# A change to a kernel

A Trainium2 kernel in Tile. Each change is traced through the code before it is run; then its result is given, and at the end why.

## The inputs

From the reference program:

~~~python
D_MODEL = 1024
BATCH = 1
SEQ = 512
DEPTH = 2
CTX_LEN = 256
GRID_W = 64
N_MOD = 6
RMS_EPS = 1e-6
NEG_INF = -1e30
D_POOL = D_MODEL // 2
POOL_WINDOWS = (2, 4, 8, 16)
D_POOL_GROUP = D_POOL // len(POOL_WINDOWS)
NA_HEAD_DIM = 64
D_NA = D_MODEL - D_POOL
NA_HEADS = D_NA // NA_HEAD_DIM
WIN_R = 8
WIN_C = 16
D_IN_EVEN = D_POOL + 3 * D_NA
RW_HEAD = 64
RW_HEADS = D_MODEL // RW_HEAD
DECAY_LORA = 64
AAA_LORA = 64
GATE_LORA = 128
GN_EPS = 64e-5
D_FF = 4 * D_MODEL
DEPTH_2 = 1
MLA_HEADS = 8
MLA_NOPE = 64
MLA_ROPE = 32
MLA_V = 64
MLA_Q_LORA = 512
MLA_KV_LORA = 256
DIL_HEADS = 8
DIL_HEAD_DIM = 64
DIL_PATTERNS = ((128, 1), (512, 4), (2048, 16))
DIL_WIDTH = DIL_HEADS * DIL_HEAD_DIM
MIX_WIDTH = MLA_HEADS * MLA_V + DIL_WIDTH
IN_COLS = MLA_Q_LORA + MLA_KV_LORA + MLA_ROPE + 3 * DIL_WIDTH
D_FF_2 = 2816
CONV_WIDTH = 3
ROPE_THETA = 10000.0
EPS = 1e-6
Q_BLOCK = 128
NEG_INF_2 = -1e30
_drawn_inputs = setup_inputs
def setup_inputs(seed=0):
    out = dict(first_inputs(seed))
    for name, value in second_inputs(seed + 1).items():
        if name != "x":
            out[name + "_2"] = value
    return out
def setup_inputs(seed=0):
    import zlib
    import numpy as np
    out = dict(_drawn_inputs(seed))
    spreads = {}
    factors = {'ev_rpb': 8.0,
     'rw_w1': 8.0,
     'rw_w2': 8.0,
     'rw_a0': 4.463,
     'rw_a1': 5.624,
     'rw_a2': 5.61,
     'rw_kk': 3.672,
     'rw_lnb': 8.0,
     'b_ada_2': 3.474,
     'g_mix_norm_2': 8.0,
     'g_q_lat_2': 8.0,
     'g_kv_lat_2': 8.0,
     'g_mla_q_nope_2': 8.0,
     'g_mla_q_pe_2': 8.0,
     'g_mla_k_nope_2': 8.0,
     'g_mla_k_pe_2': 8.0,
     'g_dil_q_2': 8.0,
     'g_dil_k_2': 8.0,
     'g_ffn_norm_2': 4.488,
     'b_conv_2': 8.0}
    for name, (base, spread) in spreads.items():
        noise = np.random.default_rng([zlib.crc32(name.encode()), seed]).standard_normal(out[name].shape)
        drawn = base * np.exp(spread * noise) if base else spread * noise
        out[name] = jnp.asarray(drawn.astype(out[name].dtype))
    for name, factor in factors.items():
        out[name] = (out[name] * factor).astype(out[name].dtype)
    return out
~~~

## The kernel

This version passes the check below. Parts that the changes do not touch are left out, as marked.

~~~python
import itertools
import math
from contextlib import ExitStack
import numpy as np
import concourse.bass as bass
import concourse.tile as tile
from concourse import mybir
F32 = mybir.dt.float32
F32R = mybir.dt.float32r
BF16 = mybir.dt.bfloat16
I32 = mybir.dt.int32
AF = mybir.ActivationFunctionType
ALU = mybir.AluOpType
AX = mybir.AxisListType
PSUM = bass.MemoryType.PSUM
DRAM = bass.MemoryType.DRAM
NX, NC_, D = 512, 256, 1024
NT = NX + NC_
NEG = -1e30
WSTART = (0, 8, 24, 32)
CH = 64
def _units(w, kb, cw):
    k, m = w.shape
    assert k == kb * 128 and m % cw == 0
    a = w.reshape(kb, 128, m // cw, cw).transpose(2, 1, 0, 3)
    return np.ascontiguousarray(a).reshape(m // cw, 128, kb * cw)
def _ada_units(w):
    a = w.reshape(2, 4, 128, 24, 256).transpose(3, 0, 2, 1, 4)
    return np.ascontiguousarray(a).reshape(24, 2, 128, 1024)
def _colv(v):
    return np.ascontiguousarray(np.asarray(v, np.float32).reshape(-1, 128).T)
COLS = {}
# ... lines 33 to 46 left out
NCOLS = _cols_layout()
CST = {}
def _consts():
# ... lines 50 to 67 left out
        tt = np.arange(64)
# ... lines 69 to 80 left out
    blk = np.concatenate([strict, incl], 1)
    parts["mscan"] = np.concatenate([blk, blk], 0)
    parts["mdiag"] = np.tile(strict[:32, :32], (4, 1))
# ... lines 84 to 110 left out
CST_ARR = _consts()
# ... lines 112 to 130 left out
    def put(name, arr):
        o, n = COLS[name]
        assert arr.shape == (128, n), (name, arr.shape)
        cols[:, o:o + n] = arr
# ... lines 135 to 209 left out
class Split:
    def __init__(self, pool, groups, tag="h", kb=8):
        self.t = {}
        for g, v, n, o in groups:
            self.t[g] = [pool.tile([128, kb, n], F32R, name=f"{tag}_{g}{p}", tag=f"{tag}_{g}{p}") for p in ("hi", "lo")]
    def tok(self, part, g):
        return self.t[g[0]][part][:, :, g[3] % NX:g[3] % NX + g[2]]
    def __call__(self, k, g):
        return [self.t[g[0]][p][:, k, g[3] % NX:g[3] % NX + g[2]] for p in (0, 1)]
class Prog:
    def __init__(self, tc, ins, out, dbg=None, stages=(0, 1, 2)):
        self.tc, self.nc, self.i, self.out, self.dbg = tc, tc.nc, ins, out, dbg
        self.stages = stages
        self.side = None
    def tap(self, name, ap):
        if self.dbg is not None and name in self.dbg:
            self.nc.sync.dma_start(self.dbg[name], ap)
    def col(self, name, j=0, n=1):
        o, k = COLS[name]
        return self.cols[:, o + j:o + j + n]
    def cst(self, name):
        o, n = CST[name]
        return self.cstt[:, o:o + n]
    def pt(self, tag, shape=(128, 512)):
        return self.psp[tag].tile(list(shape), F32, name=tag, tag=tag)
    def wload(self, src, n, queue=None):
        raw = self.wrp.tile([128, 2048], F32, name="wr", tag="wr")
        (queue or self.nc.sync).dma_start(raw[:, :n], src)
        return raw
    def wsplit(self, src, n=2048, eng=None):
        nc = self.nc
        raw = self.wload(src, n)
        hi = self.wsp.tile([128, 2048], F32R, name="wh", tag="wh")
        lo = self.wsp.tile([128, 2048], F32R, name="wl", tag="wl")
        nc.scalar.copy(hi[:, :n], raw[:, :n])
        (eng or nc.vector).tensor_tensor(lo[:, :n], raw[:, :n], hi[:, :n], ALU.subtract)
        return hi, lo
    def mm3(self, out, lhs, rhs, first=True, last=True):
        mm = self.nc.tensor.matmul
        mm(out, lhs[0], rhs[0], start=first, stop=False)
        mm(out, lhs[0], rhs[1], start=False, stop=False)
        return mm(out, lhs[1], rhs[0], start=False, stop=last)
    def split_sb(self, hi, lo, src):
        self.nc.scalar.copy(hi, src)
        self.nc.vector.tensor_tensor(lo, src, hi, ALU.subtract)
    def rsqrt_small(self, v, n, g=""):
        nc = self.nc
        r = self.small.tile([128, n], F32, name="rs_r", tag=f"rs_r{g}")
        t = self.small.tile([128, n], F32, name="rs_t", tag=f"rs_t{g}")
        nc.scalar.activation(t, v, AF.Sqrt)
        nc.vector.reciprocal(r, t)
        nc.vector.tensor_tensor(t, r, r, ALU.mult)
        nc.vector.tensor_tensor(t, t, v, ALU.mult)
        nc.vector.tensor_scalar(t, t, -0.5, 1.5, ALU.mult, ALU.add)
        nc.vector.tensor_tensor(r, r, t, ALU.mult)
        return r
    def bcast(self, r, n, bc=None, ng=1, rb=None):
        nc = self.nc
        nt = n // 128
        rb = rb or self.tmp.tile([128, 4, 128], F32, name="rb", tag="t")
        nc.vector.tensor_copy(rb[:, :nt, :].rearrange("p t (g k) -> p t g k", g=ng),
                              r.rearrange("p (t g) -> p t g", g=ng).unsqueeze(3).to_broadcast([128, nt, ng, 128 // ng]))
        bc = self.pt("st") if bc is None else bc
        for tt in range(nt):
            nc.tensor.matmul(bc[:, tt * 128:(tt + 1) * 128], rb[:, tt, :], self.cst("ident"), start=True, stop=True)
        return bc
    def norms(self):
        self.bp = self.tc.alloc_tile_pool(name=self.uniq("bp"), bufs=3, side="right")
    def uniq(self, name):
        self.nuniq = getattr(self, "nuniq", 0) + 1
        return f"{name}{self.nuniq}"
    def gt(self, g, tag="t", bufs=None):
        return self.bp.tile([128, 256], F32, name=tag, tag=f"{tag}{g}", bufs=bufs)
    def rms_bc(self, blocks, g, eps=1e-6):
        nc = self.nc
        ps = self.pt(f"s{g}")
# ... lines 286 to 291 left out
        for tt in range(2):
            nc.tensor.transpose(ps[:, 256 + tt * 128:384 + tt * 128], acc[:, tt * 128:(tt + 1) * 128], self.cst("ident"))
        v = self.small.tile([128, 2], F32, name="rms_v", tag=f"rms_v{g}")
# ... lines 295 to 297 left out
        return self.bcast(r, 256, ps, rb=self.gt(g).rearrange("p (t k) -> p t k", t=2))
    def modulate(self, blocks, g, bc, acol, scol, hi, lo, f32=None):
        nc = self.nc
        for i, b in enumerate(blocks):
# ... lines 302 to 310 left out
            nc.vector.scalar_tensor_tensor(lo[:, i, :], t, scol(i), hi[:, i, :], ALU.add, ALU.subtract)
    def residual(self, xs, ys, g, bc, gcol):
        nc = self.nc
        for i, (x, y) in enumerate(zip(xs, ys)):
            t = self.gt(g)
            nc.vector.scalar_tensor_tensor(t, y, gcol(i), bc[:, :256], ALU.mult, ALU.mult)
            nc.vector.tensor_tensor(x, x, t, ALU.add)
    def ada_vec(self, wname, bname, vecs, cgs, mod):
# ... lines 319 to 321 left out
        for cg in cgs:
            acc = [self.adap.tile([128, 256], F32, name=f"acc{v}", tag=f"acc{v}", bufs=self.ada_bufs) for v in range(nv)]
            for kq in range(4):
                raw = self.adap.tile([128, 2, 256], F32, name="adaw", tag="adaw", bufs=2)
# ... lines 326 to 338 left out
    def ada_step(self, acc, w, s, first, dve):
# ... lines 340 to 347 left out
        else:
            t = self.adap.tile([128, 256], F32, name="adat", tag="adat", bufs=3)
            nc.scalar.activation(t, w, AF.Copy, scale=s)
            nc.gpsimd.tensor_tensor(acc, acc, t, ALU.add)
    def ada_pool(self, bufs):
        self.ada_bufs = bufs
        self.adap = self.tc.alloc_tile_pool(name=self.uniq("adap"), bufs=2, side="right")
    def ada_sum(self, cg, acc, bname, mod):
        nc = self.nc
        nv = len(acc)
        ps = self.pt(self.adatag)
        for v in range(nv):
            for m in range(2):
                nc.tensor.transpose(ps[:, (m * nv + v) * 128:(m * nv + v + 1) * 128], acc[v][:, m * 128:(m + 1) * 128], self.cst("ident"))
        t = self.small.tile([128, 4], F32, name="ada_t", tag="ada_t")
        nc.vector.tensor_reduce(t[:, :2 * nv], ps[:, :256 * nv].rearrange("p (a b) -> p a b", b=128), AX.X, ALU.add)
        self.ada_bias(t, cg, nv, bname, mod)
    def ada_bias(self, ps, cg, nv, bname, mod):
        self.nc.vector.tensor_tensor(
            mod[:, cg * 2:(cg + 1) * 2, :], ps[:, :2 * nv].rearrange("p (a b) -> p a b", b=nv),
            self.col(bname, cg * 2, 2).unsqueeze(2).to_broadcast([128, 2, nv]), ALU.add)
    def pump(self, bi):
        if self.side is not None:
            with self.tc.issue_after(bi.ins):
                if next(self.side, 0) == 0:
                    self.side = None
    def drain(self):
        if self.side is not None:
            for _ in self.side:
                pass
            self.side = None
    def ada_first(self, act, mod):
# ... lines 380 to 385 left out
        for cg in range(8):
            if cg == 3:
                self.load_x()
            raws.append(room[cg] if cg < 6 else self.wrp.tile([128, 2048], F32, name="wr", tag="wr"))
            nc.sync.dma_start(raws[-1].rearrange("p (h c) -> p h c", h=2), self.i["ada0"][cg].rearrange("h p c -> p h c"))
        nc.sync.dma_start(self.x, self.i["xT"])
        sums = {}
        for cg in range(8):
# ... lines 394 to 404 left out
            acc = [self.adap.tile([128, 256], F32, name="acc", tag=f"acc{cg}{v}", bufs=1) for v in range(2)]
# ... lines 406 to 410 left out
    def run(self):
        tc, nc = self.tc, self.nc
        with ExitStack() as ctx:
            E = ctx.enter_context
            self.const = E(tc.tile_pool(name="const", bufs=1))
            self.small = E(tc.tile_pool(name="small", bufs=3))
# ... lines 417 to 420 left out
            self.dram = E(tc.tile_pool(name="dram", bufs=1, space=DRAM))
            self.cols = c.tile([128, NCOLS], F32, name="cols")
            nc.sync.dma_start(self.cols, self.i["cols"])
            self.cstt = c.tile([128, 128 + 4 + 6 + 64], F32, name="cst")
            nc.gpsimd.dma_start(self.cstt, self.i["cst"][:, :202])
            self.silu = c.tile([128, 3, 8], F32, name="silu")
            nc.scalar.activation(self.silu, self.cols[:, 0:24].rearrange("p (v k) -> p v k", v=3), AF.Silu)
            self.mod = [c.tile([128, 48, 2], F32, name="mod0"), c.tile([128, 48, 2], F32, name="mod1"),
                        c.tile([128, 48, 1], F32, name="mod2")]
# ... lines 430 to 432 left out
    def load_x(self):
        self.xp = self.tc.alloc_tile_pool(name=self.uniq("xp"), bufs=1, side="right")
        self.x = self.xp.tile([128, 8, NX], F32, name="x")
        self.ctx = self.xp.tile([128, 8, NC_], F32, name="ctx")
        self.nc.sync.dma_start(self.ctx, self.i["cT"])
    def psum(self, **bufs):
        for p in reversed(list(self.psp.values())):
            p.release()
        self.psp = {t: self.tc.alloc_tile_pool(name="ps_" + t, bufs=b, space=PSUM) for t, b in bufs.items()}
    def wpools(self, ctx, nr=2, ns=2):
        self.wrp = ctx.enter_context(self.tc.tile_pool(name="wrp", bufs=nr))
        if ns:
            self.wsp = ctx.enter_context(self.tc.tile_pool(name="wsp", bufs=ns))
    def vecs01(self):
        return self.silu[:, 0:2, :].rearrange("p v k -> p k v")
    def groups(self):
        return (("c", 1, NC_, NX), ("x", 0, NX, 0))
    def halves(self, groups):
        return tuple((g, v, 256, o + h) for g, v, n, o in groups for h in range(0, n, 256))
    def stream(self, g):
        _, v, n, o = g
        return [self.ctx[:, i, :] if v else self.x[:, i, o:o + n] for i in range(8)]
    def pair_order(self, a, fine):
        first, rest = fine[0], fine[1:]
        if len(fine) == 2:
            return [(a, fine[0]), (a + 1, fine[0]), (a, fine[1]), (a + 1, fine[1])]
        return [(a, first), (a + 1, first)] + [(u, g) for u in (a, a + 1) for g in rest]
    def ngcol(self, layer, i):
        return lambda j: self.col("ng", (layer * 4 + i) * 8 + j)
    def make_cols(self, layer, gname, part, idx, add1):
        nc = self.nc
        mod = self.mod[layer]
        nv = mod.shape[2]
        t = self.const.tile([128, 8, nv], F32, name=f"mc{layer}_{part}_{idx}")
        g = gname.unsqueeze(2).to_broadcast([128, 8, nv])
        m = mod[:, part * 8:(part + 1) * 8, :]
        if add1:
            nc.vector.scalar_tensor_tensor(t, m, 1.0, g, ALU.add, ALU.mult)
        else:
            nc.vector.tensor_tensor(t, m, g, ALU.mult)
        return t
    def layer0(self):
        tc, nc = self.tc, self.nc
        with ExitStack() as ctx:
            E = ctx.enter_context
            self.wpools(ctx)
            act = E(tc.tile_pool(name="l0act", bufs=1))
            ap = tc.alloc_tile_pool(name="l0att", bufs=1)
            kv = tc.alloc_tile_pool(name="l0kv", bufs=1)
# ... lines 482 to 498 left out
            yp = tc.alloc_tile_pool(name="l0y", bufs=1, side="right")
            y = yp.tile([128, 8, NT], F32, name="y", tag="y")
# ... lines 501 to 521 left out
        def finish(g):
            gi, v = fine.index(g), g[1]
            if g[0] not in h:
                h[g[0]] = Split(act, [q for q in groups if q[0] == g[0]])
            hs = h[g[0]]
            self.modulate(self.stream(g), gi, bcs.pop(g), lambda i: A2[:, i, v:v + 1],
                          lambda i: self.mod[layer][:, 24 + i, v:v + 1], hs.tok(0, g), hs.tok(1, g))
# ... lines 529 to 548 left out
    def mlp(self, layer, h, y, groups):
# ... lines 550 to 555 left out
        with ExitStack() as ctx:
            hp = ctx.enter_context(tc.tile_pool(name="hid", bufs=3))
            tp = ctx.enter_context(tc.tile_pool(name="hidt", bufs=2))
            fine = self.halves(groups)
            for j in range(8):
                fs = [[hp.tile([128, 2, nt], F32R, name=f) for f in ("fh", "fl")] for u in range(2)]
                w = {}
                for u, g in self.pair_order(0, fine) if j == 0 else [(u, g) for u in range(2) for g in groups]:
# ... lines 564 to 566 left out
                    for m in range(2):
# ... lines 568 to 573 left out
                        r = tp.tile([128, 512], F32, name="relu")
# ... lines 575 to 606 left out
    def even_mixer(self, act, ap, kv, h):
        tc, nc = self.tc, self.nc
        vd = self.dram.tile([NX, 512], F32, name="v_rows")
        ahl = [ap.tile([128, 4, NT], F32R, name=n) for n in ("a_hi", "a_lo")]
        qP = kv.tile([128, 4, NT], F32, name="qP")
        kT = kv.tile([128, 4, NT], F32, name="kT")
        vctx = kv.tile([128, 2, 512], F32, name="vctx")
        groups = self.groups()
        def cols(ps, w, m, g):
            _, v, n, o = g
            for k in range(8):
                s = slice(k * 256 + m * 128, k * 256 + (m + 1) * 128)
                bi = self.mm3(ps[:, :n], (w[0][:, s], w[1][:, s]), h(k, g), k == 0, k == 7)
            return bi
# ... lines 621 to 634 left out
        with ExitStack() as ctx:
            E = ctx.enter_context
            p1 = E(tc.tile_pool(name="ev1", bufs=2))
            p2 = E(tc.tile_pool(name="ev2", bufs=2))
            pp = E(tc.tile_pool(name="ev", bufs=1))
            po = pp.tile([128, 4, NT], F32, name="po")
            poolw = pp.tile([128, 512], F32, name="poolw", bufs=1)
            nc.gpsimd.dma_start(poolw, self.i["poolw"])
            for u in (6, 7):
                w = self.wsplit(self.i["evin"][u])
                c0 = (u - 6) * 256
                for tt in range(6):
# ... lines 647 to 653 left out
                    if tt < 4:
                        vs = p1.tile([128, 256], F32, name="vs", tag="psum_w")
# ... lines 656 to 675 left out
            def pooling():
                for u in (0, 1):
                    w = self.wsplit(self.i["evin"][u])
                    for m in range(2):
                        pss = [self.pt("mm") for g in groups]
                        for k in range(8):
                            s = slice(k * 256 + m * 128, k * 256 + (m + 1) * 128)
                            for ps, g in zip(pss, groups):
                                self.mm3(ps[:, :g[2]], (w[0][:, s], w[1][:, s]), h(k, g), k == 0, k == 7)
                            yield
                        for ps, g in zip(pss, groups):
                            self.pool_group(p1, u * 2 + m, ps, g[2], g[3], poolw, po)
# ... lines 688 to 702 left out
    def pool_group(self, p2, gi, ps, n, o, poolw, po):
        nc = self.nc
        W = n + 16
        up = p2.tile([128, NX + 16], F32, name="up", tag="up", bufs=1)
# ... lines 707 to 710 left out
        for i in range(gi + 1):
            nxt = p2.tile([128, NX + 16], F32, name="psum_w", tag="psum_w")
# ... lines 713 to 716 left out
        t = p2.tile([128, NX + 16], F32, name="pool_t", tag="psum_w")
# ... lines 718 to 722 left out
        ps = self.pt("st")
        nc.tensor.matmul(ps[:, :n], poolw[:, gi * 128:(gi + 1) * 128], t[:, :n], start=True, stop=True)
        nc.scalar.activation(po[:, gi, o:o + n], ps[:, :n], AF.Copy, scale=self.col("psc", gi))
    def attend(self, p2, qt, b, qP, kT, vd, vctx, chi, clo):
        nc = self.nc
        O = self.pt("st")
        if b is not None:
            ws = WSTART[b]
            vwin = p2.tile([128, 2, 512], F32, name="vwin", tag="vwin")
            for r in range(8):
                nc.sync.dma_start(vwin[(r % 4) * 32:(r % 4) * 32 + 32, r // 4, :], vd[r * 64 + ws:r * 64 + ws + 32, :])
        for hb in range(4):
            if b is not None:
                nab = p2.tile([128, 2, 256], F32, name="nab", tag="nab")
                nc.sync.dma_start(nab, self.i["nab"][b][:, hb * 512:(hb + 1) * 512].rearrange("p (h k) -> p h k", h=2))
            es = []
            for hh in range(2):
                r = slice(hh * 64, hh * 64 + 64)
                S = self.pt("a")
                e = p2.tile([128, 512], F32, name="e", tag="e", bufs=3)
                m = p2.tile([128, 4], F32, name="m", tag="m", bufs=4)
# ... lines 744 to 776 left out
    def pv(self, pool, out, es, vs):
# ... lines 778 to 780 left out
        for e in es:
# ... lines 782 to 784 left out
            pT = pool.tile([128, 512], F32, name="pT", tag="pT", bufs=3)
# ... lines 786 to 791 left out
    def layer1(self, bcs):
        tc, nc = self.tc, self.nc
        dt = lambda n, shape: self.dram.tile(shape, F32, name=n)
        self.b0, self.b1 = dt("b0", [16, 128, NT]), dt("b1", [16, 128, NT])
# ... lines 796 to 800 left out
        with ExitStack() as ctx:
            E = ctx.enter_context
            with ExitStack() as ctx2:
                self.wpools(ctx2)
                A1 = self.make_cols(1, self.col("ng", 32, 8), 1, 0, True)
                self.features(ctx2, A1, bcs)
                nc.sync.dma_start(xd, self.x)
                self.xp.release()
            self.psum(a=3, f=1, b0=1, b1=1, y=2)
            with ExitStack() as ctx2:
                self.scan(ctx2)
            self.psum(mm=4, s0=1, s1=1, s2=1, b=1)
            self.adatag = "b"
        self.xp = tc.alloc_tile_pool(name="xp", bufs=1)
        self.x = self.xp.tile([128, 8, NX], F32, name="x")
        nc.sync.dma_start(self.x, xd)
        gr = (("x", 0, NX, 0),)
        with ExitStack() as ctx:
            E = ctx.enter_context
            self.wpools(ctx)
            self.norms()
            act = E(tc.tile_pool(name="l1act", bufs=1))
            zp = E(tc.tile_pool(name="l1z", bufs=3))
            cat = Split(act, gr, "cat")
            y = act.tile([128, 8, NX], F32, name="y")
            for i in range(8):
                z = zp.tile([128, NX], F32, name="z")
# ... lines 828 to 836 left out
    def features(self, ctx, A1, bcs):
        tc, nc = self.tc, self.nc
        E = ctx.enter_context
        hp = E(tc.tile_pool(name="l1h", bufs=1))
        hx, hc = hp.tile([128, 8, NX + 2], F32, name="hx"), hp.tile([128, 8, NC_ + 2], F32, name="hc")
        xx, xc = hp.tile([128, 8, NX], F32, name="xx"), hp.tile([128, 8, NC_], F32, name="xc")
# ... lines 843 to 859 left out
        self.psum(mm=4, st=3, a=1)
        self.tmp = E(tc.tile_pool(name="tmp", bufs=3))
        hp = E(tc.tile_pool(name="l1m", bufs=1))
        p2 = E(tc.tile_pool(name="l1f", bufs=2))
        def mix(j, groups):
            hi = hp.tile([128, 8, NT], F32R, name="mixh", tag="mixh")
            lo = hp.tile([128, 8, NT], F32R, name="mixl", tag="mixl")
            for i in range(8):
                for g, v, n, o in groups:
                    h, d = (hc, xc) if g == "c" else (hx, xx)
                    t = self.tmp.tile([128, 512], F32, name="mix_t", tag="t")
                    nc.vector.scalar_tensor_tensor(t[:, :n], d[:, i, :], self.col("mu", j * 8 + i), h[:, i, 1:n + 1], ALU.mult, ALU.add)
                    self.split_sb(hi[:, i, o:o + n], lo[:, i, o:o + n], t[:, :n])
            return hi, lo
        both, xo = self.groups(), (("x", 0, NX, 0),)
        def lora(j, u, groups, evac):
            hi, lo = mix(j, groups)
            w = self.wsplit(self.i["lora1"][u], 1024)
            for g, v, n, o in groups:
                ps = self.pt("mm")
                for k in range(8):
                    s = slice(k * 128, (k + 1) * 128)
                    self.mm3(ps[:, :n], (w[0][:, s], w[1][:, s]), (hi[:, k, o:o + n], lo[:, k, o:o + n]), k == 0, k == 7)
                evac(g, n, ps)
        def evac_dir(dst, func):
            def f(g, n, ps):
                o = 0 if g == "c" else NC_
                nc.scalar.activation(dst[0:64, o:o + n], ps[0:64, :n], func)
                nc.scalar.activation(dst[64:128, o:o + n][:, ::-1], ps[64:128, :n], func)
            return f
        def split(t, n):
            hi, lo = (hp.tile([128, NT], F32R, name=k, tag=k) for k in ("lr_hi", "lr_lo"))
            self.split_sb(hi[:, :n], lo[:, :n], t[:, :n])
            return hi, lo
        def lora2(wname, t, bias, dst, sigmoid):
            hi, lo = split(t, NT)
            w = self.wsplit(self.i[wname])
            for h in range(16):
                s = slice(h * 128, (h + 1) * 128)
                u = p2.tile([128, NT], F32, name="lr_out", tag=("kblk", "kkblk", "rev")[h % 3])
# ... lines 900 to 906 left out
        hw = hp.tile([128, 2, 16], F32, name="hw")
        nc.vector.tensor_scalar(hw[:, 0, :], self.col("w0", 0, 16), 0.5, None, ALU.mult)
        nc.vector.tensor_scalar(hw[:, 1, :], self.col("a0", 0, 16), 0.5, None, ALU.mult)
        cmat = hp.tile([128, 128], F32, name="cmat")
        o, n = CST["cmat"]
        nc.gpsimd.dma_start(cmat, self.i["cst"][:, o:o + n])
        def hidden():
            return p2.tile([128, NT], F32, name="lr", tag="rev")
# ... lines 915 to 921 left out
        def evac_g(g, n, ps):
            nc.scalar.activation(t[:, :NX], ps, AF.Tanh, scale=0.5)
            nc.vector.tensor_scalar(t[:, :NX], t[:, :NX], 0.5, 0.5, ALU.mult, ALU.add)
# ... lines 925 to 927 left out
        for b in range(8):
# ... lines 929 to 931 left out
            u = p2.tile([128, NT], F32, name="g_out", tag=("kblk", "kkblk", "rev")[b % 3])
            nc.scalar.copy(u[:, :NX], ps)
            nc.sync.dma_start(self.gd[s, :], u[:, :NX])
        def rev(src, n, b, fwd, bwd):
            r = p2.tile([128, NT], F32, name="rev", tag="rev")
            if n == NT:
                nc.gpsimd.tensor_copy(r[:, 0:NC_][:, ::-1], src[:, 0:NC_])
                nc.gpsimd.tensor_copy(r[:, NC_:NT][:, ::-1], src[:, NC_:NT])
            else:
                nc.gpsimd.tensor_copy(r[:, 0:n][:, ::-1], src)
            nc.sync.dma_start(fwd[2 * b:2 * b + 2, 0:64, :], src)
            nc.sync.dma_start(bwd[2 * b:2 * b + 2, 64:128, :], r[:, :n])
# ... lines 944 to 956 left out
        def evac_k(b, pss):
            t = p2.tile([128, NT], F32, name="kblk", tag="kblk")
            kk = p2.tile([128, NT], F32, name="kkblk", tag="kkblk")
            kc = self.col("kk", b)
            ss = self.pt("st")
            for i, (ps, o, n) in enumerate(((pss[0], 0, NC_), (pss[1], NC_, NX))):
                nc.scalar.copy(t[:, o:o + n], ps[:, :n])
                sq = self.tmp.tile([128, 512], F32, name="sq", tag="t")
# ... lines 965 to 968 left out
            v = self.small.tile([128, 12], F32, name="kkv", tag="kkv")
# ... lines 970 to 977 left out
        def evac_v(b, pss):
            t = p2.tile([128, NT], F32, name="vblk", tag="kblk")
# ... lines 980 to 982 left out
            r = p2.tile([128, NT], F32, name="rev", tag="rev")
            nc.gpsimd.tensor_copy(r[:, 0:NC_][:, ::-1], t[:, 0:NC_])
            nc.gpsimd.tensor_copy(r[:, NC_:NT][:, ::-1], t[:, NC_:NT])
            for d, src in enumerate((t, r)):
                vt = p2.tile([128, 6, 128], F32, name="vtb", tag="kkblk")
# ... lines 988 to 994 left out
        def evac_r(b, pss):
            t = p2.tile([128, NT], F32, name="rblk", tag="kblk")
            nc.scalar.copy(t[:, :NX], pss[0])
            rev(t[:, :NX], NX, b, self.rd, self.rd)
        proj(0, "wr", xo, evac_r)
    def scan(self, ctx):
        tc, nc = self.tc, self.nc
        E = ctx.enter_context
        self.tmp = E(tc.tile_pool(name="tmp", bufs=3))
        cp = E(tc.tile_pool(name="sc_c", bufs=1))
        fp = E(tc.tile_pool(name="sc_f", bufs=1))
        f2 = E(tc.tile_pool(name="sc_f2", bufs=2))
        hp = E(tc.tile_pool(name="sc_h", bufs=4))
        sp = E(tc.tile_pool(name="sc_s", bufs=1))
        s2 = E(tc.tile_pool(name="sc_s2", bufs=2))
        zp = E(tc.tile_pool(name="sc_z", bufs=2))
        def const(name):
            o, n = CST[name]
            t = cp.tile([128, n], F32, name="c_" + name)
            nc.gpsimd.dma_start(t, self.i["cst"][:, o:o + n])
            return t
        mscan, mdiag = const("mscan"), const("mdiag")
        mreset = cp.tile([128, NT], BF16, name="mreset")
        nc.vector.memset(mreset, 1.0)
        nc.vector.memset(mreset[:, ::CH], 0.0)
        P = cp.tile([128, NT // CH, 1 + CH], F32, name="P")
        nc.vector.memset(P[:, :, 0:1], 1.0)
        T = cp.tile([128, 24, 64], F32, name="T")
        for q in (0, 2):
            nc.gpsimd.memset(T[q * 32:q * 32 + 32, :, 32:64], 0.0)
        al = cp.tile([128, 2, 16], F32, name="al")
        be = cp.tile([128, 2, 16], F32, name="be")
        ka = self.col("ka", 0, 16)
        for slot in range(2):
            rb, rk_ = (slice(0, 64), slice(64, 128)) if slot == 0 else (slice(64, 128), slice(0, 64))
            nc.vector.memset(al[rb, slot, :], -0.5)
            nc.vector.memset(be[rb, slot, :], -0.5)
            nc.vector.tensor_scalar(al[rk_, slot, :], ka[rk_], 0.5, None, ALU.mult)
            nc.vector.tensor_scalar(be[rk_, slot, :], ka[rk_], -0.5, 1.0, ALU.mult, ALU.add)
        for blk in range(8):
            self.scan_block(blk, mscan, mreset, mdiag, P, T, al, be, fp, f2, hp, sp, s2, zp)
    def scan_block(self, blk, mscan, mreset, mdiag, P, T, al, be, fp, f2, hp, sp, s2, zp):
        nc = self.nc
        C0 = math.exp(-0.5)
        NP = NT // CH
        ident = self.cst("ident")
        rows = slice(blk * 128, (blk + 1) * 128)
        cb = f"b{blk % 2}"
        Ld = sp.tile([128, 32, 64], F32, name="Ld", tag="Ld", bufs=2)
        nc.gpsimd.memset(Ld[:, 24:, :], 0.0)
        vb = f2.tile([128, NX], F32, name="vb", tag="vb", bufs=3)
        nc.sync.dma_start(vb, self.vd[rows, :])
        rk = f2.tile([128, 2, 64], F32, name="rk", tag="rk")
        nc.gpsimd.tensor_copy(rk, self.col("rk", blk * 2, 2).unsqueeze(2).to_broadcast([128, 2, 64]))
        dr = (slice(0, 64), slice(64, 128))
        PC = s2.tile([128, 2, NP], F32, name="PC", tag="PC", bufs=3)
        heads = []
        for hd in range(2):
            h = blk * 2 + hd
            def load(name, n, src):
                t = fp.tile([128, n], F32, name=name, tag=name)
                nc.sync.dma_start(t, src[h])
                return t
            base0, base1, rd = load("base0", NT, self.b0), load("base1", NT, self.b1), load("rdup", NX, self.rd)
            s, ta = load("sg", NT, self.sd), load("ta", NT, self.td)
            cs = fp.tile([128, NT], F32, name="cs", tag="cs")
# ... lines 1061 to 1065 left out
            f0 = fp.tile([128, NT], F32, name="f0", tag="sg")
# ... lines 1067 to 1071 left out
            for g in range(3):
                t = fp.tile([128, 4, 2, CH], F32, name="bk", tag="bk", bufs=6)
# ... lines 1074 to 1078 left out
            for g in range(3):
                G = hp.tile([128, 7 if g else 4, 4, CH], F32, name="G", tag=f"G{g > 0}", bufs=12 if g else 5)
                gs = slice(g * 256, (g + 1) * 256)
                for d, kk in enumerate((base0, base1)):
                    nc.vector.tensor_tensor(G[dr[d], d], v3(kk[dr[d], gs]), P[dr[d], g * 4:(g + 1) * 4, :CH], ALU.mult)
                if g:
                    nc.vector.tensor_tensor(G[:, 6], v3(rd[:, (g - 1) * 256:g * 256]), P[:, g * 4:(g + 1) * 4, 1:], ALU.mult)
                Gs.append(G)
            pr = fp.tile([128, NX], F32, name="prod", tag="cs")
            nc.vector.tensor_tensor(pr[0:64, :], rd[0:64, :], ta[0:64, NC_:], ALU.mult)
            nc.vector.tensor_tensor(pr[64:128, :][:, ::-1], rd[64:128, :], f0[64:128, NC_:], ALU.mult)
            bon = self.pt("f")
            vr = slice(hd * 64, hd * 64 + 64)
            nc.tensor.matmul(bon[vr, :], rk[:, hd, :], pr, start=True, stop=True)
            nc.vector.tensor_tensor(vb[vr, :], vb[vr, :], bon[vr, :], ALU.mult)
            heads.append((Gs, bk))
        def products(g, hd):
            Gs, bk = heads[hd]
            p0, na, G = g * 4, 2 if g else 1, Gs[g]
            pss = [self.pt("a").rearrange("p (c a t) -> p c a t", c=4, a=2) for d in range(2)]
# ... lines 1099 to 1112 left out
            nc.gpsimd.tensor_tensor(bg, bg, PC[:, hd, p0:p0 + 4].unsqueeze(2).to_broadcast([128, 4, 128]), ALU.mult)
        def turn(g, hd):
            Gs, bk = heads[hd]
            pt = self.pt("a")
            for c in range(4):
                nc.tensor.transpose(pt[:, c * 128:(c + 1) * 128], bk[g][:, c].rearrange("p a t -> p (a t)"), ident)
            nc.scalar.copy(Gs[g][:, 2:4].rearrange("p d c k -> p c d k"), pt.rearrange("p (c d k) -> p c d k", c=4, d=2))
# ... lines 1120 to 1125 left out
        M = sp.tile([128, 32, 32], F32, name="M")
        tmp = sp.tile([128, 32 * 32], F32, name="Mt", tag="Mt")
# ... lines 1128 to 1136 left out
        Tt = Ld[:, :, :32]
        Dd = sp.tile([128, 32, 32], F32, name="Dd", tag="Mt")
        nc.vector.transpose(Tt.rearrange("p u t -> p t u"), M)
        nc.vector.transpose(Dd.rearrange("p u s -> p s u"), M.rearrange("p t s -> p s t"))
        for q in range(4):
            r = slice(q * 32, q * 32 + 32)
            c0 = (q % 2) * 32
            nc.scalar.copy(T[r, :, c0:c0 + 32], Dd[r, :24, :])
        for hd in range(2):
            fps = self.pt(cb)
            for p in range(NP):
                for d in range(2):
                    a, b = d * 64, d * 64 + 32
                    nc.tensor.matmul(fps[b:b + 32, p * 32:(p + 1) * 32], Ld[a:a + 32, hd * NP + p, 32:64], Dd[a:a + 32, hd * NP + p, :],
                                     start=True, stop=True)
            Fs = M.rearrange("p a b -> p (a b)")[:, hd * NP * 32:(hd + 1) * NP * 32]
            for d in range(2):
                b = d * 64 + 32
                nc.scalar.copy(Fs[b:b + 32, :], fps[b:b + 32, :NP * 32])
            tps = self.pt(cb)
            for p in range(NP):
                for d in range(2):
                    a, b = d * 64, d * 64 + 32
                    nc.tensor.matmul(tps[b:b + 32, p * 32:(p + 1) * 32], Tt[b:b + 32, hd * NP + p, :], Fs[b:b + 32, p * 32:(p + 1) * 32],
                                     start=True, stop=True)
            for d in range(2):
                b = d * 64 + 32
                nc.scalar.copy(T[b:b + 32, hd * NP:(hd + 1) * NP, 0:32], tps[b:b + 32, :NP * 32].rearrange("p (c k) -> p c k", k=32))
        def fold(g):
            n = 2 if g else 1
            for hd in range(2):
                G = heads[hd][0][g]
                pp = self.pt(cb).rearrange("p (c a k) -> p c a k", c=4, a=2)
                for c in range(4):
                    for d in range(2):
                        nc.tensor.matmul(pp[dr[d], c, :n, :], T[dr[d], hd * NP + g * 4 + c, :],
                                         G[dr[d], 2 + d:6 + d:2, c, :] if g else G[dr[d], 2 + d, c, :].unsqueeze(1), start=True, stop=True)
                for d in range(2):
                    o = G[dr[d], 2 + d:6 + d:2] if g else G[dr[d], 2 + d].unsqueeze(1)
                    nc.scalar.copy(o.rearrange("p a c k -> p c a k"), pp[dr[d], :, :n, :])
        Y = (self.pt("y"), self.pt("y"))
        ZU = [None] * (NP + 1)
        def new_zu(p):
            t = zp.tile([128, 2, 2, 2, 64], F32, name="ZU", tag=f"ZU{blk % 2}")
            if p < NP:
                for d in range(2):
                    r = slice(64, 128) if d == 0 else slice(0, 64)
                    src = self.vt[d, p * CH:(p + 1) * CH, rows]
                    nc.sync.dma_start(t[r, d].rearrange("p z h k -> p z (h k)"), src.unsqueeze(1).to_broadcast([64, 2, 128]))
            return t
# ... lines 1187 to 1189 left out
        fold(0)
        for p in range(NP):
            if p + 1 < NP:
                ZU[p + 1] = new_zu(p + 1)
            zu, g, c = ZU[p], p // 4, p % 4
            ps = self.pt(cb)
            h3 = lambda o: ps[:, o:o + 128].rearrange("p (h k) -> p h k", h=2)
            x3, z3 = h3(0), h3(128)
            for hd in range(2):
                for d in range(2):
                    nc.tensor.matmul(x3[dr[d], hd, :], heads[hd][0][g][:, d, c, :], zu[:, d, 0, hd, :], start=True, stop=True)
            nc.scalar.copy(zu[dr[0], 0, 1], x3[dr[0]])
            nc.vector.tensor_copy(zu[dr[1], 1, 1], x3[dr[1]])
            if p + 1 < NP:
                zd = s2.tile([128, 2, 64], F32, name="zdec", tag=f"zdec{blk % 2}", bufs=1)
                for d in range(2):
                    nc.gpsimd.tensor_tensor(zd[dr[d]], zu[dr[d], d, 0], PC[dr[d], :, p].unsqueeze(2).to_broadcast([64, 2, 64]), ALU.mult)
            if p + 1 < NP:
                for hd in range(2):
                    for d in range(2):
                        nc.tensor.matmul(z3[dr[d], hd, :], heads[hd][0][g][:, 2 + d, c, :], zu[:, d, 1, hd, :], start=True, stop=True)
                for d in range(2):
                    nc.vector.tensor_tensor(ZU[p + 1][dr[d], d, 0], zd[dr[d]], z3[dr[d]], ALU.add)
            if p >= 4:
                yc = slice((p - 4) * 64, (p - 3) * 64)
                for hd in range(2):
                    for d in range(2):
                        nc.tensor.matmul(Y[d][dr[hd], yc], zu[dr[d], d, 0, hd, :], heads[hd][0][g][dr[d], 6, c, :], start=True, stop=False)
                for d in range(2):
                    for hd in range(2):
                        nc.tensor.matmul(Y[d][dr[hd], yc], zu[:, d, 1, hd, :], heads[hd][0][g][:, 4 + d, c, :], start=False, stop=True)
            if p in (1, 5):
                fold(g + 1)
        y = self.tmp.tile([128, NX], F32, name="ysb", tag="t")
        nc.scalar.copy(y, Y[0])
        nc.vector.tensor_tensor(y, y, Y[1][:, ::-1], ALU.add)
        if blk == 0:
            self.tap("ysum0", y)
        sq = self.tmp.tile([128, 512], F32, name="sq", tag="t")
        nc.scalar.activation(sq, y, AF.Square)
        ss = self.pt(cb)
        for tt in range(4):
            nc.tensor.matmul(ss[:, tt * 2:tt * 2 + 2], sq[:, tt * 128:(tt + 1) * 128], self.cst("sel64"), start=True, stop=True)
        v = self.small.tile([128, 8], F32, name="gnv", tag="gnv")
        nc.vector.tensor_scalar(v, ss[:, :8], 64e-5, None, ALU.add)
        r = self.rsqrt_small(v, 8)
        bc = self.bcast(r, NX, self.pt(cb), ng=2)
        nc.vector.scalar_tensor_tensor(y, y, self.col("lng", blk), bc, ALU.mult, ALU.mult)
        nc.vector.scalar_tensor_tensor(y, y, self.col("lnb", blk), vb, ALU.add, ALU.add)
        g = f2.tile([128, NX], F32, name="g", tag="g", bufs=1)
        nc.sync.dma_start(g, self.gd[rows, :])
        nc.vector.tensor_tensor(y, y, g, ALU.mult)
        nc.sync.dma_start(self.zd[rows, :], y)
    def dense(self, ps, n, w, stride, off, act, o=0):
        hi, lo = act
        k1 = hi.shape[1]
        for k in range(k1):
            s = slice(k * stride + off, k * stride + off + 128)
            self.mm3(ps[:, :n], (w[0][:, s], w[1][:, s]), (hi[:, k, o:o + n], lo[:, k, o:o + n]), k == 0, k == k1 - 1)
    def rope_tables(self, p, t2, which):
        nc = self.nc
        ang = t2.tile([128, NX], F32, name="ang", tag="ang")
        k = t2.tile([128, NX], F32, name="angk", tag="angk")
# ... lines 1253 to 1264 left out
        sin = p.tile([128, NX], F32, name="sin" + which)
        cos = p.tile([128, NX], F32, name="cos" + which)
# ... lines 1267 to 1273 left out
    def head_norm(self, t2, ps, sel, gcol, dst, rows=slice(0, 128)):
        nc = self.nc
        t = t2.tile([128, NX], F32, name="hn_t", tag="hn_t")
        nc.scalar.copy(t, ps)
        sq = self.tmp.tile([128, 512], F32, name="sq", tag="t")
        nc.scalar.activation(sq, ps, AF.Square)
        ss = self.pt("st")
        for tt in range(4):
            nc.tensor.matmul(ss[:, tt * 2:tt * 2 + 2], sq[:, tt * 128:(tt + 1) * 128], sel, start=True, stop=True)
        v = self.small.tile([128, 8], F32, name="hnv", tag="gnv")
        nc.vector.tensor_scalar(v, ss[:, :8], 1e-6, None, ALU.add)
        bc = self.bcast(self.rsqrt_small(v, 8), NX, ng=2)
        nc.vector.scalar_tensor_tensor(dst[rows], t[rows], gcol[rows], bc[rows], ALU.mult, ALU.mult)
    def rope(self, t2, q, rot, cos, sin, dst, rows=slice(0, 128)):
        nc = self.nc
        ps = self.pt("a")
        nc.tensor.matmul(ps, rot, q, start=True, stop=True)
        t = t2.tile([128, NX], F32, name="rope_t", tag="hn_t")
        nc.vector.tensor_tensor(t[rows], ps[rows], sin[rows], ALU.mult)
        nc.vector.tensor_tensor(q[rows], q[rows], cos[rows], ALU.mult)
        nc.vector.tensor_tensor(dst[rows], q[rows], t[rows], ALU.add)
    def stage2(self, bcs):
# ... lines 1296 to 1298 left out
        with ExitStack() as ctx:
            E = ctx.enter_context
            p = E(tc.tile_pool(name="s2a", bufs=1))
            QD, KD = p.tile([128, 4, NX], F32, name="QD"), p.tile([128, 4, NX], F32, name="KD")
            vdt = p.tile([128, 4, 512], F32, name="vdt")
            ctx1 = ctx.enter_context(ExitStack())
            p1 = ctx1.enter_context(tc.tile_pool(name="s2a1", bufs=1))
            qlh, qll = p1.tile([128, 4, NX], F32R, name="qlh"), p1.tile([128, 4, NX], F32R, name="qll")
            kvh, kvl = p1.tile([128, 2, NX], F32R, name="kvh"), p1.tile([128, 2, NX], F32R, name="kvl")
            kpe = p1.tile([128, NX], F32, name="kpe")
            self.ropec = {}
            for n in ("rotd", "rotm", "invfd", "invfm", "sgnd", "sgnm"):
                o, k = CST[n]
                t = p1.tile([128, k], F32, name="c_" + n)
                nc.gpsimd.dma_start(t, self.i["cst"][:, o:o + k])
                self.ropec[n] = t
            sc = p1.tile([128, 2], F32, name="scg")
            nc.vector.tensor_scalar(sc[:, 0:1], self.col("gq"), 96.0 ** -0.5, None, ALU.mult)
            nc.vector.tensor_scalar(sc[:, 1:2], self.col("gdq"), 0.125, None, ALU.mult)
            with ExitStack() as ctx2:
                E2 = ctx2.enter_context
                self.wpools(ctx2)
                self.tmp = E2(tc.tile_pool(name="tmp", bufs=3))
                t2 = E2(tc.tile_pool(name="s2t", bufs=2))
                h1 = E2(tc.tile_pool(name="s2h", bufs=1))
                A1 = self.make_cols(2, self.col("gmix", 0, 8), 1, 0, True)
                pi = t2.tile([128, NX], I32, name="posi", tag="hn_t")
                nc.gpsimd.dma_start(pi, self.i["pos"].to_broadcast([128, NX]))
                self.posf = h1.tile([128, NX], F32, name="posf")
# ... lines 1328 to 1330 left out
                hi = h1.tile([128, 8, NX], F32R, name="h_hi")
                lo = h1.tile([128, 8, NX], F32R, name="h_lo")
# ... lines 1333 to 1338 left out
                lat = h1.tile([128, 6, NX], F32, name="lat")
# ... lines 1340 to 1344 left out
                for u in range(9):
# ... lines 1346 to 1354 left out
                    for m in range(2):
# ... lines 1356 to 1360 left out
                        else:
                            isq = b < 10
                            qn = t2.tile([128, NX], F32, name="qn", tag="qn")
# ... lines 1364 to 1373 left out
            pb = E(tc.tile_pool(name="s2b", bufs=1, side="right"))
            Q, K = pb.tile([128, 8, NX], F32, name="Q"), pb.tile([128, 8, NX], F32, name="K")
            vm = pb.tile([128, 4, 512], F32, name="vm")
            with ExitStack() as ctx2:
                E2 = ctx2.enter_context
                self.wpools(ctx2)
                self.tmp = E2(tc.tile_pool(name="tmp", bufs=3))
                t2 = E2(tc.tile_pool(name="s2t", bufs=2))
# ... lines 1382 to 1394 left out
                for u in range(2):
                    w = self.wsplit(self.i["wqb"][u])
                    for m in range(4):
                        ps = self.pt("mm")
                        self.dense(ps, NX, w, 512, m * 128, (qlh, qll))
                        qn = t2.tile([128, NX], F32, name="qn", tag="qn")
# ... lines 1401 to 1403 left out
            with ExitStack() as ctx2:
                E2 = ctx2.enter_context
                act = E2(tc.tile_pool(name="s2act", bufs=1))
                chi, clo = act.tile([128, 8, NX], F32R, name="c_hi"), act.tile([128, 8, NX], F32R, name="c_lo")
                with ExitStack() as ctx3:
                    t2 = ctx3.enter_context(tc.tile_pool(name="s2at", bufs=2))
                    t1 = ctx3.enter_context(tc.tile_pool(name="s2am", bufs=1))
                    self.psum(mm=2, st=2, a=2, b=2)
                    masks = []
                    for n in ("mcaus", "mdil"):
                        o, k = CST[n]
                        t = t1.tile([128, k], F32, name="c_" + n)
# ... lines 1416 to 1430 left out
        self.psum(mm=6, s0=1, s1=1)
        with ExitStack() as ctx:
            E = ctx.enter_context
            self.wpools(ctx)
            self.norms()
            p = E(tc.tile_pool(name="s2f", bufs=1))
            A2 = self.make_cols(2, self.col("gffn", 0, 8), 4, 1, True)
            hi, lo = p.tile([128, 8, NX], F32R, name="h_hi"), p.tile([128, 8, NX], F32R, name="h_lo")
            y = p.tile([128, 8, NX], F32, name="y")
# ... lines 1440 to 1444 left out
            hp = E(tc.tile_pool(name="s2hid", bufs=14))
            t2 = E(tc.tile_pool(name="s2ft", bufs=2))
            for half in range(2):
                hid = []
                for m in range(half * 11, half * 11 + 11):
                    w = self.wsplit(self.i["wup"][m])
                    uv = []
                    for gv in range(2):
# ... lines 1453 to 1455 left out
                        t = t2.tile([128, NX], F32, name="conv", tag=f"conv{gv}")
# ... lines 1457 to 1463 left out
                    fh, fl = hp.tile([128, NX], F32R, name="fh"), hp.tile([128, NX], F32R, name="fl")
# ... lines 1465 to 1478 left out
    def cst_selm(self, p):
        o, n = CST["selm"]
        self.selm = p.tile([128, n], F32, name="c_selm")
        self.nc.gpsimd.dma_start(self.selm, self.i["cst"][:, o:o + n])
        return self.selm
    def causal(self, t2, i, kind, mask, Q, K, vm, QD, KD, vdt, chi, clo):
# ... lines 1485 to 1487 left out
        O = self.pt("st")
        v = vm if kind == 0 else vdt
        for hb in range(4):
            es = []
            for h in (hb * 2, hb * 2 + 1):
                S = self.pt("a")
# ... lines 1494 to 1498 left out
                s = t2.tile([128, 512], F32, name="s", tag="s", bufs=3)
                m = t2.tile([128, 4], F32, name="m", tag="m", bufs=4)
# ... lines 1501 to 1509 left out
_OUT = ((8, 128, NX), "float32")
def kernel(**inputs):
    import concourse.bacc as bacc
    from concourse.bass_utils import run_bass_kernel_spmd
    arrays = prep(inputs)
    nc = bacc.Bacc("TRN2", target_bir_lowering=False, num_devices=1)
    ins = {k: nc.dram_tensor(f"in_{k}_dram", v.shape, mybir.dt.from_np(v.dtype), kind="ExternalInput").ap() for k, v in arrays.items()}
    out = nc.dram_tensor("out_0_dram", _OUT[0], F32, kind="ExternalOutput").ap()
    with tile.TileContext(nc, schedule_with_timeline_sim=True) as tc:
        Prog(tc, ins, out).run()
    r = run_bass_kernel_spmd(nc, [{f"in_{k}_dram": v for k, v in arrays.items()}], core_ids=[0])
    y = r.results[0]["out_0_dram"].reshape(D, NX)
    return np.ascontiguousarray(y.T).reshape(1, NX, D)
~~~

## The check

Each version is built for the chip and then run in the instruction-level simulator with its race detector on. The run must end, and the outputs must be finite and agree with the reference within bounds. A version can fail by a data race, a semaphore race, a deadlock, NaN or inf, wrong values, a read of memory that it has not written, or a refusal by the build. The simulator fills memory that was never written with NaN and refuses most reads of bytes that still belong to an earlier tile. Tile gives a tile its slot at its first write; tiles of one tag take their slots in the order in which the code first writes them, while other ready work may be reordered; a deadlock over slots is found when the kernel is built.

## Change 1, to the kernel above

~~~diff
--- before.py
+++ after.py
@@ -1143,21 +1143,21 @@
             c0 = (q % 2) * 32
             nc.scalar.copy(T[r, :, c0:c0 + 32], Dd[r, :24, :])
         for hd in range(2):
-            fps = self.pt(cb)
+            fps = self.pt("f")
             for p in range(NP):
                 for d in range(2):
                     a, b = d * 64, d * 64 + 32
                     nc.tensor.matmul(fps[b:b + 32, p * 32:(p + 1) * 32], Ld[a:a + 32, hd * NP + p, 32:64], Dd[a:a + 32, hd * NP + p, :],
                                      start=True, stop=True)
-            Fs = M.rearrange("p a b -> p (a b)")[:, hd * NP * 32:(hd + 1) * NP * 32]
+            Fs = Ld[:, hd * NP:(hd + 1) * NP, 32:64]
             for d in range(2):
                 b = d * 64 + 32
-                nc.scalar.copy(Fs[b:b + 32, :], fps[b:b + 32, :NP * 32])
-            tps = self.pt(cb)
+                nc.scalar.copy(Fs[b:b + 32], fps[b:b + 32, :NP * 32].rearrange("p (c k) -> p c k", k=32))
+            tps = self.pt("f")
             for p in range(NP):
                 for d in range(2):
                     a, b = d * 64, d * 64 + 32
-                    nc.tensor.matmul(tps[b:b + 32, p * 32:(p + 1) * 32], Tt[b:b + 32, hd * NP + p, :], Fs[b:b + 32, p * 32:(p + 1) * 32],
+                    nc.tensor.matmul(tps[b:b + 32, p * 32:(p + 1) * 32], Tt[b:b + 32, hd * NP + p, :], Fs[b:b + 32, p, :],
                                      start=True, stop=True)
             for d in range(2):
                 b = d * 64 + 32
@@ -1166,7 +1166,7 @@
             n = 2 if g else 1
             for hd in range(2):
                 G = heads[hd][0][g]
-                pp = self.pt(cb).rearrange("p (c a k) -> p c a k", c=4, a=2)
+                pp = self.pt("f").rearrange("p (c a k) -> p c a k", c=4, a=2)
                 for c in range(4):
                     for d in range(2):
                         nc.tensor.matmul(pp[dr[d], c, :n, :], T[dr[d], hd * NP + g * 4 + c, :],
@@ -1174,7 +1174,7 @@
                 for d in range(2):
                     o = G[dr[d], 2 + d:6 + d:2] if g else G[dr[d], 2 + d].unsqueeze(1)
                     nc.scalar.copy(o.rearrange("p a c k -> p c a k"), pp[dr[d], :, :n, :])
-        Y = (self.pt("y"), self.pt("y"))
+        Y = self.pt("y")
         ZU = [None] * (NP + 1)
         def new_zu(p):
             t = zp.tile([128, 2, 2, 2, 64], F32, name="ZU", tag=f"ZU{blk % 2}")
@@ -1187,7 +1187,8 @@
         ZU[0] = new_zu(0)
         for d in range(2):
             nc.gpsimd.memset(ZU[0][d * 64:d * 64 + 64, d, 0], 0.0)
-        fold(0)
+        for g in range(3):
+            fold(g)
         for p in range(NP):
             if p + 1 < NP:
                 ZU[p + 1] = new_zu(p + 1)
@@ -1211,29 +1212,26 @@
                 for d in range(2):
                     nc.vector.tensor_tensor(ZU[p + 1][dr[d], d, 0], zd[dr[d]], z3[dr[d]], ALU.add)
             if p >= 4:
-                yc = slice((p - 4) * 64, (p - 3) * 64)
+                yc = slice((p - 4) * 64, (p - 3) * 64), slice((11 - p) * 64, (12 - p) * 64)
+                tk = slice(None), slice(None, None, -1)
                 for hd in range(2):
                     for d in range(2):
-                        nc.tensor.matmul(Y[d][dr[hd], yc], zu[dr[d], d, 0, hd, :], heads[hd][0][g][dr[d], 6, c, :], start=True, stop=False)
+                        nc.tensor.matmul(Y[dr[hd], yc[d]], zu[dr[d], d, 0, hd, :], heads[hd][0][g][dr[d], 6, c, tk[d]], start=p < 8, stop=False)
                 for d in range(2):
                     for hd in range(2):
-                        nc.tensor.matmul(Y[d][dr[hd], yc], zu[:, d, 1, hd, :], heads[hd][0][g][:, 4 + d, c, :], start=False, stop=True)
-            if p in (1, 5):
-                fold(g + 1)
+                        nc.tensor.matmul(Y[dr[hd], yc[d]], zu[:, d, 1, hd, :], heads[hd][0][g][:, 4 + d, c, tk[d]], start=False, stop=p >= 8)
         y = self.tmp.tile([128, NX], F32, name="ysb", tag="t")
-        nc.scalar.copy(y, Y[0])
-        nc.vector.tensor_tensor(y, y, Y[1][:, ::-1], ALU.add)
+        nc.scalar.copy(y, Y)
         if blk == 0:
             self.tap("ysum0", y)
         sq = self.tmp.tile([128, 512], F32, name="sq", tag="t")
         nc.scalar.activation(sq, y, AF.Square)
-        ss = self.pt(cb)
         for tt in range(4):
-            nc.tensor.matmul(ss[:, tt * 2:tt * 2 + 2], sq[:, tt * 128:(tt + 1) * 128], self.cst("sel64"), start=True, stop=True)
+            nc.tensor.matmul(Y[:, tt * 2:tt * 2 + 2], sq[:, tt * 128:(tt + 1) * 128], self.cst("sel64"), start=True, stop=True)
         v = self.small.tile([128, 8], F32, name="gnv", tag="gnv")
-        nc.vector.tensor_scalar(v, ss[:, :8], 64e-5, None, ALU.add)
+        nc.vector.tensor_scalar(v, Y[:, :8], 64e-5, None, ALU.add)
         r = self.rsqrt_small(v, 8)
-        bc = self.bcast(r, NX, self.pt(cb), ng=2)
+        bc = self.bcast(r, NX, Y, ng=2)
         nc.vector.scalar_tensor_tensor(y, y, self.col("lng", blk), bc, ALU.mult, ALU.mult)
         nc.vector.scalar_tensor_tensor(y, y, self.col("lnb", blk), vb, ALU.add, ALU.add)
         g = f2.tile([128, NX], F32, name="g", tag="g", bufs=1)
~~~

### Trace

1. The hunks, in order.
- Hunk 1: `fps` and `tps` move from PSUM tag `cb` to tag `"f"` (bufs 1). `Fs` moves from a view of `M` to `Ld[:, hd*NP:(hd+1)*NP, 32:64]`, shape [128, 12, 32]. The copy and the matmul operand are reshaped to match.
- Hunk 2: `pp` in `fold` moves to tag `"f"`.
- Hunk 3: `Y` becomes one tile of tag `"y"`, [128, 512] fp32, one bank, in place of two.
- Hunk 4: `fold(0)`, `fold(1)`, `fold(2)` all run before the `p` loop.
- Hunk 5a: both directions accumulate into `Y`. Columns are `yc[d]`, the moving operand is reversed by `tk[1]`, and the flags become `start=p < 8`, `stop=p >= 8`. The folds at `p` = 1, 5 go.
- Hunk 5b: the add of `Y[1][:, ::-1]` goes. `ss` and `bc` reuse `Y`.

2. Constants. NP = 768/64 = 12, so `p` runs 0..11 and the `Y` matmuls run for `p` = 4..11. `dr[hd]` is partitions 0:64 or 64:128, two quadrants each. The output partitions depend on `hd` only. Both `d` therefore write the same bank and the same quadrants, at different columns.

3. Column map. `yc[0]` is chunk p−4 and `yc[1]` is chunk 11−p, 64 columns each.
- p=4: chunks 0 and 7
- p=5: chunks 1 and 6
- p=6: chunks 2 and 5
- p=7: chunks 3 and 4
- p=8: chunks 4 and 3
- p=11: chunks 7 and 0

The old code put backward chunk p−4 at columns (p−4)·64+t of `Y[1]` and reversed it, giving column 511−(p−4)·64−t = (11−p)·64 + (63−t). The new chunk 11−p with reversed moving columns gives the same place. The index map is right. Each chunk is opened at `p` < 8 by one direction and is meant to receive the other direction at `p` ≥ 8 with `start=False`.

4. Do the written-bits survive for that plan? The Trainium skill, "PSUM — Partial Sum Buffer", states that a matmul with the first flag clears the bits, not the data, over the whole 2 KiB bank on the quadrants it writes. It also states that a matmul without the flag adds where the bit is set and overwrites where it is clear. The Trainium skill, "TensorE: Matmul & The Clock Gate", states that matmuls start and end in program order. Trace p=4, hd=0, call the first-loop matmul A and the second-loop matmul B:
- A(hd0, d0), start: clears quadrants 0–1 of the bank, writes chunk 0, sets its bits.
- A(hd0, d1), start: clears quadrants 0–1 again, chunk 0's bits included, writes chunk 7.
- The same pair for hd1 on quadrants 2–3.
- B(d0, hd0), `start=False`: chunk 0's bits are clear, so it overwrites A's term.
- B(d1, hd0): chunk 7's bits are set, so it adds.

Chunk 0 holds B alone for the forward direction. At p=4 the initial state `zu[dr[d], d, 0]` has passed four context chunks, so A is not zero. The old code kept the two directions in two banks, which is what kept their start flags apart.

5. Could Tile's scheduler order these differently? If A(d0), B(d0), A(d1), B(d1) were issued instead, the fault in step 4 would vanish, but the next one remains. The recurrence `ZU[p + 1][dr[d], d, 0] = zd + z3` makes trip p+1's `Y` matmuls depend on trip p's state.

6. Across trips, in written order. At p=5, A(d0) clears the bits of chunks 0 and 7. At p=6 the bits of 1 and 6 are cleared, and at p=7 those of 2 and 5. After p=7 only chunks 3 and 4 have bits set.
- p=8: chunks 4 and 3 accumulate onto set bits.
- p=9: A(d0) into chunk 5 finds clear bits and overwrites the backward result of p=6. A(d1) into chunk 2 overwrites the forward result. B then adds.
- p=10: chunks 6 and 1 go the same way.
- p=11: chunks 7 and 0 likewise.

Six of eight chunks hold one direction only, and chunk 3 lacks the forward A term. All eight opening matmuls per head carry `start=True` into the same bank and quadrants. Keeping a chunk's sum would need its p ≥ 8 matmuls to run before any later start. Chunk 0's second visit needs the state of p=11 and follows its p=4 write, chunk 1's needs p=10 and follows its p=5 write. Chunk 7 opens at p=4 as well and closes at p=11, so one of chunks 0 and 7 opens second and clears the other, unless the other has already closed. Only by pushing whole open/close sequences apart past p=11 could a schedule avoid this, and Tile keeps TensorE matmuls that write one bank of one tile in queue order, so the p=4 matmuls stay ahead of those of the later trips. The loss is certain.

7. Row tiles in one bank. A(d0) reads partitions 0:64 and A(d1) partitions 64:128, so they are different row tiles, K=64, now adjacent on TensorE and writing one bank and the same quadrants. The PSUM page warns that two TensorE writes from different row tiles of one tiling mode into one bank and quadrant raise a collision, and that software must order them. In the old code `Y[0]` and `Y[1]` were separate tiles, and the row-tiled pairs `pp[dr[d]]` and `fps[b:b + 32]` land in different quadrants. Here nothing printed puts a wait between A(hd, d0) and A(hd, d1). At p=4 these two come before any overwrite from step 4. This is a bank conflict met at the first `Y` trip of block 0.

8. `Fs` inside `Ld`. The `fps` matmuls read `Ld[a:a + 32, .., 32:64]` on partitions 0:32 and 64:96. The copies write partitions 32:64 and 96:128, columns 32:64. `Tt` is columns 0:32. The regions are disjoint, and `tps` reads only rows `b:b + 32` just written. Earlier readers of `Ld` are in lines left out.

9. Tag `"f"`, one slot. The order is `bon`, `bon`, `fps`, `tps`, `fps`, `tps`, six `pp`, and each is read out before the next is written. The next block's `bon` waits for this block's last `pp`, which needs nothing from the next block. No cycle shows. `fold(1)` and `fold(2)` touch `G[.., 2:6]` of their own group, whose scan readers now come later. The `products` and `turn` calls are left out.

10. Reuse of `Y`. The `sel64` matmuls overwrite columns 0:8 after `sq`, which follows the copy to `y`. `bcast` overwrites after `r`, which follows `v`'s read of `Y[:, :8]`. The data chain orders both.

11. The reversed moving operand is an fp32 step of −1 on SBUF. The Trainium skill does not say whether TensorE accepts it, so a refusal is possible, not shown.

12. Weighing. Two faults follow from printed lines. On a chip the cleared bits give wrong finite values on every schedule. The row-tile writes into one bank and quadrant arise at p=4 of block 0, with nothing ordering them, and a race detector that covers bank conflicts would stop there first. The forecast is a failure, the bank conflict first, wrong values otherwise.

Verdict before the run: it fails with a data race (chance of passing: 3 in 100).

### Result

The version failed with a data race.

~~~text
PsumBankConflict: PSUM bank conflict (core 0): PE WRITE(y_14069) and the earlier PE WRITE(y_14069) both use PSUM bank 6, partitions 0-31, and nothing orders them: the earlier instruction is PE instruction #7161 and engine PE is only synchronized with PE instructions through #7160. PSUM collision: two Tensor Engine matmuls from different row tiles (stationary operands at SBUF partitions 0 and 64, tiling mode 64x64) write the same PSUM bank quadrant (partitions 0-63 and 0-63) without ordering. The PE array runs different row tiles of one tiling mode concurrently; on trn2 this is NRT error 1004 (PSUM_COLLISION) at 4 or more fp32 columns per matmul and silently wrong sums at 1-2 columns.
Prior Instruction I-14236 :  PE Matmult wait:S[DVE_49]>=1548 out=[dt.float32@y_14069_set:[[512, 64], [1, 64]]] in=[dt.float32@G_13683_set+1536:[[1792, 64], [1, 64]], dt.float32@ZU_14198_set:[[512, 64], [1, 64]]] start_tensor_calc=True stop_tensor_calc=False tile_size=(64, 64) tile_position=(0, 0) 
Current Instruction I-14237 :  PE Matmult out=[dt.float32@y_14069_set+448:[[512, 64], [1, 64]]] in=[dt.float32@G_13683_set+116287:[[1792, 64], [-1, 64]], dt.float32@ZU_14198_set+33024:[[512, 64], [1, 64]]] start_tensor_calc=True stop_tensor_calc=False tile_size=(64, 64) tile_position=(64, 0) 
~~~

## Trying a fix

Step 7 found this fault: I-14236 and I-14237 are A(hd0, d0) and A(hd0, d1) at p=4, row tiles 0 and 64, both writing y_14069 in bank 6. Separate banks per direction order nothing yet stop the collision, and also cure the cleared bits of steps 4 and 6.

~~~diff
--- before.py
+++ after.py
@@ -1175,5 +1175,5 @@
                     o = G[dr[d], 2 + d:6 + d:2] if g else G[dr[d], 2 + d].unsqueeze(1)
                     nc.scalar.copy(o.rearrange("p a c k -> p c a k"), pp[dr[d], :, :n, :])
-        Y = self.pt("y")
+        Y = (self.pt("y"), self.pt("y"))
         ZU = [None] * (NP + 1)
         def new_zu(p):
@@ -1217,10 +1217,11 @@
                 for hd in range(2):
                     for d in range(2):
-                        nc.tensor.matmul(Y[dr[hd], yc[d]], zu[dr[d], d, 0, hd, :], heads[hd][0][g][dr[d], 6, c, tk[d]], start=p < 8, stop=False)
+                        nc.tensor.matmul(Y[d][dr[hd], yc[d]], zu[dr[d], d, 0, hd, :], heads[hd][0][g][dr[d], 6, c, tk[d]], start=True, stop=False)
                 for d in range(2):
                     for hd in range(2):
-                        nc.tensor.matmul(Y[dr[hd], yc[d]], zu[:, d, 1, hd, :], heads[hd][0][g][:, 4 + d, c, tk[d]], start=False, stop=p >= 8)
+                        nc.tensor.matmul(Y[d][dr[hd], yc[d]], zu[:, d, 1, hd, :], heads[hd][0][g][:, 4 + d, c, tk[d]], start=False, stop=True)
         y = self.tmp.tile([128, NX], F32, name="ysb", tag="t")
-        nc.scalar.copy(y, Y)
+        nc.scalar.copy(y, Y[0])
+        nc.vector.tensor_tensor(y, y, Y[1], ALU.add)
         if blk == 0:
             self.tap("ysum0", y)
@@ -1228,9 +1229,9 @@
         nc.scalar.activation(sq, y, AF.Square)
         for tt in range(4):
-            nc.tensor.matmul(Y[:, tt * 2:tt * 2 + 2], sq[:, tt * 128:(tt + 1) * 128], self.cst("sel64"), start=True, stop=True)
+            nc.tensor.matmul(Y[0][:, tt * 2:tt * 2 + 2], sq[:, tt * 128:(tt + 1) * 128], self.cst("sel64"), start=True, stop=True)
         v = self.small.tile([128, 8], F32, name="gnv", tag="gnv")
-        nc.vector.tensor_scalar(v, Y[:, :8], 64e-5, None, ALU.add)
+        nc.vector.tensor_scalar(v, Y[0][:, :8], 64e-5, None, ALU.add)
         r = self.rsqrt_small(v, 8)
-        bc = self.bcast(r, NX, Y, ng=2)
+        bc = self.bcast(r, NX, Y[0], ng=2)
         nc.vector.scalar_tensor_tensor(y, y, self.col("lng", blk), bc, ALU.mult, ALU.mult)
         nc.vector.scalar_tensor_tensor(y, y, self.col("lnb", blk), vb, ALU.add, ALU.add)
~~~

Each bank of the pair now takes one row tile's K=64 writes, and each chunk is opened and closed in one trip, so no later start clears an open sum. Tag "y" has the two slots needed; the next block waits for this block's bcast reads, with no cycle. The reversed columns already match, so the add needs no reversal. The early folds, tag "f" and Fs in Ld stay; a fault hidden in them or in the reuse of Y[0] is the remaining risk, and a modest one. Chance of passing: 88 in 100.

The patched version passed the check.

The run bears out that separate banks remove the collision, and the patched version passes; it was not run on a chip. The patch cures the fault and adds no wait between the two row tiles. It gives up the single accumulation bank: both slots of tag `"y"` serve one block again, and the add of the two sums returns. A semaphore wait between the two row tiles would be another place to mend, but would leave the written-bits fault. No run tested that second fault alone.

## Why change 1 failed

The rule that decides is in the message, and the Trainium skill, "PSUM — Partial Sum Buffer", agrees: different row tiles of one tiling mode must not write one bank and quadrant unordered, disjoint columns or not. At 64 columns per matmul a trn2 chip would raise error 1004, so this is real harm. Before the change, `Y = (self.pt("y"), self.pt("y"))` gave each direction, and so each row tile, its own bank.

The trace in hindsight. Step 7 decided it, and step 12 ranked the conflict first. The message does not name the block, so step 7's "block 0" is likely, not shown.

The patched version keeps the reversed moving operand, `Fs` in `Ld`, tag `"f"`, the three early folds and the reuse of a `Y` bank for `ss` and `bc`. Its pass bears out steps 8, 9 and 10 in the check and settles step 11's doubt for the build and the simulator. It bears out the column map of step 3 too, since the two banks are added without a reversal.

The wrong values of steps 4 and 6 were never run: the conflict stopped the failing version, and in the patched version each chunk opens and closes within one trip.

To carry over. When two PSUM tiles are merged into one bank, list each matmul's stationary start partition and output partitions: different row tiles of one tiling mode that write the same bank and quadrant with nothing to order them can collide, even at disjoint columns. Check also whether any `start=True` falls while another group is open in that bank and quadrant.
